# A change to a kernel

A Trainium2 kernel in Tile. Each change is traced through the code before it is run; then its result is given, and at the end why.

## The inputs

From the reference program:

~~~python
D_MODEL = 2048
BATCH = 1
SEQ = 256
DEPTH = 1
DEC_BATCH = 8
DEC_SEQ = 8
PAST_LEN = 2048
PAGE_SIZE = 128
MIX_WIDTH = D_MODEL
RET_WIDTH = MIX_WIDTH // 2
CONV_WIDTH = MIX_WIDTH - RET_WIDTH
RET_HEADS = 8
RET_DIM = RET_WIDTH // RET_HEADS
RET_CHUNK = 128
CONV_K = 3
ROPE_BASE = 10000.0
N_MEM = 256
XA_HEADS = 4
XA_DIM = D_MODEL // XA_HEADS
D_FF = -(-8 * D_MODEL // (3 * 256)) * 256
IN_COLS = 4 * RET_WIDTH + 3 * CONV_WIDTH
RMS_EPS = 1e-6
GN_EPS = 1e-5
kernel_name = "hybrid_retention_shortconv_memxattn_step"
_drawn_inputs = setup_inputs
def setup_inputs(seed: int = 0) -> dict:
    key = jax.random.key(seed)
    ks = jax.random.split(key, 24)
    f32 = jnp.float32
    def nrm(k, shape, scale=1.0):
        return jax.random.normal(k, shape, f32) * scale
    def gain(k, shape):
        return 1.0 + 0.05 * jax.random.normal(k, shape, f32)
    return {
        "x_prompt": nrm(ks[0], (BATCH, SEQ, D_MODEL)),
        "x_sample": nrm(ks[1], (DEC_BATCH, DEC_SEQ, D_MODEL)),
        "mem_prompt": nrm(ks[2], (BATCH, N_MEM, D_MODEL)),
        "state_ret": nrm(ks[3], (DEPTH, DEC_BATCH, RET_HEADS, RET_DIM, RET_DIM)),
        "state_conv": nrm(ks[4], (DEPTH, DEC_BATCH, CONV_K - 1, CONV_WIDTH)),
        "cache_mem_k": nrm(ks[5], (DEPTH, DEC_BATCH, N_MEM, XA_HEADS, XA_DIM)),
        "cache_mem_v": nrm(ks[6], (DEPTH, DEC_BATCH, N_MEM, XA_HEADS, XA_DIM)),
        "ln_mix_g": gain(ks[7], (DEPTH, D_MODEL)),
        "w_in": nrm(ks[8], (DEPTH, D_MODEL, IN_COLS), D_MODEL ** -0.5),
        "conv_w": nrm(ks[9], (DEPTH, CONV_K, CONV_WIDTH), CONV_K ** -0.5),
        "ret_gn_g": gain(ks[10], (DEPTH, RET_WIDTH)),
        "w_mix_out": nrm(ks[11], (DEPTH, MIX_WIDTH, D_MODEL), MIX_WIDTH ** -0.5),
        "ln_mem_g": gain(ks[12], (DEPTH, D_MODEL)),
        "ln_xa_g": gain(ks[13], (DEPTH, D_MODEL)),
        "w_xq": nrm(ks[14], (DEPTH, D_MODEL, D_MODEL), D_MODEL ** -0.5),
        "w_mk": nrm(ks[15], (DEPTH, D_MODEL, D_MODEL), D_MODEL ** -0.5),
        "w_mv": nrm(ks[16], (DEPTH, D_MODEL, D_MODEL), D_MODEL ** -0.5),
        "w_xo": nrm(ks[17], (DEPTH, D_MODEL, D_MODEL), D_MODEL ** -0.5),
        "ln_ffn_g": gain(ks[18], (DEPTH, D_MODEL)),
        "w_gate": nrm(ks[19], (DEPTH, D_MODEL, D_FF), D_MODEL ** -0.5),
        "w_up": nrm(ks[20], (DEPTH, D_MODEL, D_FF), D_MODEL ** -0.5),
        "w_down": nrm(ks[21], (DEPTH, D_FF, D_MODEL), D_FF ** -0.5),
        "final_g": gain(ks[22], (D_MODEL,)),
    }
def setup_inputs(seed=0):
    import zlib
    import numpy as np
    out = dict(_drawn_inputs(seed))
    spreads = {}
    factors = {'ret_gn_g': 3.284, 'ln_xa_g': 8.0, 'ln_ffn_g': 2.779}
    for name, (base, spread) in spreads.items():
        noise = np.random.default_rng([zlib.crc32(name.encode()), seed]).standard_normal(out[name].shape)
        drawn = base * np.exp(spread * noise) if base else spread * noise
        out[name] = __import__('jax').numpy.asarray(drawn.astype(out[name].dtype))
    for name, factor in factors.items():
        out[name] = (out[name] * factor).astype(out[name].dtype)
    return out
~~~

## The kernel

This version passes the check below. Parts that the changes do not touch are left out, as marked.

~~~python
from collections import deque
from contextlib import ExitStack
import numpy as np
import concourse.bass as bass
import concourse.tile as tile
from concourse import mybir
from concourse.masks import make_identity
from concourse._compat import with_exitstack
F32 = mybir.dt.float32
F32R = mybir.dt.float32r
AF = mybir.ActivationFunctionType
ALU = mybir.AluOpType
AX = mybir.AxisListType
ENG = mybir.EngineType
PSUM = bass.MemoryType.PSUM
P = 128
D = 2048
KT = D // P
TP = 256
NB, TS = 8, 8
T = TP + NB * TS
NM = 256
H, HD = 8, 128
RW = H * HD
XH, XD = 4, 512
DFF = 5632
PAST = 2048
EPS = 1e-6
GEPS = 1e-5
PADDED = 3 * P
PHASES = ((0, 8), (8, 7), (15, 7))
X_COLS = (256, 256, 512, 512, 512)
RATE_RET, RATE_XQ, RATE_KV = 0.45, 1.0, 1.0
PACE = 5
LN_MIX, LN_MEM, LN_XA, LN_FFN, LN_OUT, GN_G, CONV_W = 0, 16, 32, 48, 64, 80, 88
N_ROWS = 112
def decays():
    h = np.arange(H, dtype=np.float32)
    return np.log((1.0 - 2.0 ** (-5.0 - h)).astype(np.float32)).astype(np.float64)
def shape_constants():
    half = HD // 2
    inv = (10000.0 ** (-np.arange(half) / half)).astype(np.float32)
    pos = np.concatenate([np.arange(TP), np.tile(PAST + np.arange(TS), NB)]).astype(np.float32)
    ang = (inv[:, None] * pos[None, :]).astype(np.float64)
    cos, sin = np.cos(ang), np.sin(ang)
    rot = np.stack([np.concatenate([cos, cos]), np.concatenate([-sin, sin])], 1)
    lg = decays()
    scale = HD ** -0.5
    i = np.arange(TP)
    rel = i[None, :] - i[:, None]
    row = np.arange(P)
    b = 2 * (row // 32) + (row % 32) // TS
    t = row % TS
    real = row % 32 < 2 * TS
    rel_s = t[None, :] - t[:, None]
    live_s = real[:, None] & real[None, :] & (b[:, None] == b[None, :]) & (rel_s >= 0)
    ret = np.zeros((H, P, 772))
    for h in range(H):
        g = lg[h]
        full = np.where(rel >= 0, np.exp(np.maximum(rel, 0) * g), 0.0) * scale
        ret[h, :, 0:256] = full[0:P]
        ret[h, :, 256:384] = full[P:, P:]
        ret[h, :, 384:512] = np.where(live_s, np.exp(np.maximum(rel_s, 0) * g), 0.0) * scale
        for p in range(2):
            mine = real & (b % 2 == p)
            ret[h, :, 512 + P * p:640 + P * p] = np.where(mine, np.exp((t + 1) * g), 0.0)[None, :]
            ret[h, :, 768 + p] = np.exp((TP - 1 - P * p - row) * g) * scale
            ret[h, :, 770 + p] = np.where(mine, np.exp((TS - 1 - t) * g), 0.0) * scale
    own = np.stack([real & (b % 2 == p) for p in range(2)], 1)
    return rot.astype(np.float32), ret.astype(np.float32), own.astype(np.float32)
class Weights:
    def __init__(self, nc, raw_pool, part_pool, plan, load_ahead, split_ahead):
        self.nc, self.raw_pool, self.part_pool, self.plan = nc, raw_pool, part_pool, plan
        self.load_ahead, self.split_ahead = load_ahead, split_ahead
        self.raw, self.parts, self.subs = {}, {}, []
        for n, (w, k0, kc, c0, cc) in enumerate(plan):
            step = max(1, 512 // cc)
            for s in range(0, kc, step):
                self.subs.append((n, s, min(step, kc - s)))
        self.loaded = self.split = self.used = 0
    def load_to(self, n):
        while self.loaded < min(n, len(self.plan)):
            w, k0, kc, c0, cc = self.plan[self.loaded]
            raw = self.raw_pool.tile([P, kc, cc], F32, tag="w_raw", name=f"w_raw{self.loaded}")
            self.nc.sync.dma_start(
                out=raw,
                in_=w[k0 * P:(k0 + kc) * P, c0:c0 + cc].rearrange("(k p) c -> p k c", p=P),
            )
            self.raw[self.loaded] = raw
            self.loaded += 1
    def split_to(self, n):
        while self.split < min(n, len(self.subs)):
            c, s, kc = self.subs[self.split]
            self.load_to(c + 1 + self.load_ahead)
            cc = self.plan[c][4]
            src = self.raw[c][:, s:s + kc, :]
            hi = self.part_pool.tile([P, kc, cc], F32R, tag="w_hi", name=f"w_hi{self.split}")
            lo = self.part_pool.tile([P, kc, cc], F32R, tag="w_lo", name=f"w_lo{self.split}")
            self.nc.scalar.copy(out=hi, in_=src)
            self.nc.vector.tensor_tensor(out=lo, in0=src, in1=hi.bitcast(F32), op=ALU.subtract)
            self.parts[self.split] = (hi, lo)
            self.split += 1
    def next(self):
        n = self.used
        self.used += 1
        self.split_to(n + 1 + self.split_ahead)
        c, s, kc = self.subs[n]
        hi, lo = self.parts.pop(n)
        return self.plan[c][1] + s, kc, hi, lo
@with_exitstack
def step_kernel(ctx, tc, a, o):
    nc = tc.nc
    V, S, G, PE, DMA, OUT = nc.vector, nc.scalar, nc.gpsimd, nc.tensor, nc.sync, nc.gpsimd
    lg = decays()
    ctx.enter_context(tc.manual_schedule(engines={ENG.PE, ENG.Activation, ENG.DVE}))
    const = ctx.enter_context(tc.tile_pool(name="const", bufs=1))
    state = ctx.enter_context(tc.tile_pool(name="state", bufs=1))
    wraw = ctx.enter_context(tc.tile_pool(name="wraw", bufs=4))
    wpart = ctx.enter_context(tc.tile_pool(name="wpart", bufs=5))
    small = ctx.enter_context(tc.tile_pool(name="small", bufs=2))
    psacc = ctx.enter_context(tc.tile_pool(name="psacc", bufs=4, space=PSUM))
    psmix = ctx.enter_context(tc.tile_pool(name="psmix", bufs=4, space=PSUM))
    count = [0]
    def uid(s):
        count[0] += 1
        return f"{s}_{count[0]}"
    def acc_tile():
        return psacc.tile([P, 512], F32, tag="acc", name=uid("acc"))
    def mix_tile():
        return psmix.tile([P, 512], F32, tag="mix", name=uid("mix"))
    def mm3(out, ah, al, bh, bl, start, stop):
        PE.matmul(out, ah, bh, start=start, stop=False)
        PE.matmul(out, ah, bl, start=False, stop=False)
        PE.matmul(out, al, bh, start=False, stop=stop)
# ... lines 135 to 156 left out
    for p0, npair in PHASES:
# ... lines 158 to 160 left out
        for g in range(8):
            k, left = 2 * p0, 2 * npair
            while left:
                n = min(4, left)
                plan.append((w_down, k, n, 256 * g, 256))
                k, left = k + n, left - n
# ... lines 167 to 169 left out
    def tick(rate):
        credit[0] = min(credit[0] + rate, max(2.0, rate))
        while credit[0] >= 1.0 and background:
            try:
                next(background[0])
            except StopIteration:
                background.popleft()
            else:
                credit[0] -= 1.0
    def drain():
        while background:
            credit[0] = 1.0
            tick(0.0)
    ident = const.tile([P, P], F32, name="ident")
    make_identity(nc, ident)
    ones = const.tile([P, P], F32, name="ones")
    V.memset(ones, 1.0)
    mean_col = const.tile([P, 1], F32, name="mean_col")
    V.memset(mean_col, 1.0 / D)
    neg_half = const.tile([P, 4], F32, name="neg_half")
    V.memset(neg_half, -0.5)
    gains = const.tile([P, N_ROWS], F32, name="gains")
    x_res = state.tile([P, KT, T], F32, name="x_res")
    a_hi = state.tile([P, KT, T], F32R, name="a_hi")
    a_lo = state.tile([P, KT, T], F32R, name="a_lo")
    def gain(base, k):
        return gains[:, base + k:base + k + 1]
    def split_gain(hi, lo, src, g):
        S.activation(out=hi, in_=src, func=AF.Copy, scale=g)
        V.scalar_tensor_tensor(out=lo, in0=src, scalar=g, in1=hi.bitcast(F32), op0=ALU.mult,
                               op1=ALU.subtract)
    def split(hi, lo, src):
        S.copy(out=hi, in_=src)
        V.tensor_tensor(out=lo, in0=src, in1=hi.bitcast(F32), op=ALU.subtract)
    def inv_root(out, var, eps):
        n = var.shape[-1]
        v = small.tile([P, n], F32, tag="inv_root", name=uid("inv_root"))
        V.tensor_scalar(out=v, in0=var, scalar1=eps, scalar2=None, op0=ALU.add)
        G.tensor_tensor(out=out, in0=v, in1=neg_half[:, 0:n], op=ALU.pow)
    def across(dst, cols, scale=None):
        diags = []
        for j in range(3):
            n = min(P, T - P * j)
            diag = small.tile([P, P], F32, tag="diag", name=uid("diag"), bufs=3)
            V.tensor_scalar(out=diag[:n, :n], in0=ident[:n, :n], scalar1=cols[:n, j:j + 1],
                            scalar2=scale, op0=ALU.mult, op1=ALU.bypass if scale is None else ALU.mult)
            diags.append(diag)
        yield
        ps = mix_tile()
        for j, diag in enumerate(diags):
            n = min(P, T - P * j)
            PE.matmul(ps[:, P * j:P * j + n], ones[:n, :], diag[:n, :n], start=True, stop=True)
        S.copy(out=dst, in_=ps[:, 0:T])
    def token_stats(*sqs):
        ps = mix_tile()
        for j in range(3):
            n = min(P, T - P * j)
            for i, sq in enumerate(sqs):
                PE.matmul(ps[:n, j:j + 1], sq[:, P * j:P * j + n], mean_col, start=(i == 0),
                          stop=(i == len(sqs) - 1))
        v = small.tile([P, 3], F32, tag="tok_v", name=uid("tok_v"))
        V.memset(v[64:P, 2:3], 1.0)
        V.tensor_scalar(out=v[:, 0:2], in0=ps[:, 0:2], scalar1=EPS, scalar2=None, op0=ALU.add)
        V.tensor_scalar(out=v[0:64, 2:3], in0=ps[0:64, 2:3], scalar1=EPS, scalar2=None, op0=ALU.add)
        r = small.tile([P, 3], F32, tag="tok_r", name=uid("tok_r"))
        G.tensor_tensor(out=r, in0=v, in1=neg_half[:, 0:3], op=ALU.pow)
        return r
    def add_square(sq, x, first):
        if first:
            S.activation(out=sq, in_=x, func=AF.Square)
        else:
            t = small.tile([P, T], F32, tag="sq_t", name=uid("sq_t"), bufs=1)
            S.activation(out=t, in_=x, func=AF.Square)
            G.tensor_tensor(out=sq, in0=sq, in1=t, op=ALU.add)
    r_tab = const.tile([P, T], F32, name="r_tab")
    sq_sum = const.tile([P, T], F32, name="sq_sum")
    mixer = ExitStack()
    mixc = mixer.enter_context(tc.tile_pool(name="mixc", bufs=1))
    r_sq = mixc.tile([P, T], F32, name="r_sq")
    rot_c = mixc.tile([P, T], F32, name="rot_c")
    rot_s = mixc.tile([P, T], F32, name="rot_s")
    conv0 = mixc.tile([P, 8, 2 * NB], F32, name="conv0")
    loading = ExitStack()
    ld = loading.enter_context(tc.tile_pool(name="ld", bufs=1, side="right"))
    rot = ld.tile([P, 2, T], F32, name="rot")
    conv_buf = ld.tile([2 * NB, RW], F32, name="conv_buf")
    ssq_x = ld.tile([P, 3, len(X_COLS)], F32, name="ssq_x")
    V.memset(ssq_x, 0.0)
    rows = [ld.tile([n, P], F32, name=f"rows{i}") for i, n in enumerate((KT, N_ROWS - KT))]
    DMA.dma_start(out=rows[0], in_=a["ln_mix_g"][0].rearrange("(r c) -> r c", c=P))
    for at, name in ((LN_MEM, "ln_mem_g"), (LN_XA, "ln_xa_g"), (LN_FFN, "ln_ffn_g"),
                     (LN_OUT, "final_g"), (GN_G, "ret_gn_g")):
        src = a[name] if name == "final_g" else a[name][0]
        n = src.shape[0] // P
        OUT.dma_start(out=rows[1][at - KT:at - KT + n, :], in_=src.rearrange("(r c) -> r c", c=P))
    OUT.dma_start(out=rows[1][CONV_W - KT:N_ROWS - KT, :],
                  in_=a["conv_w"][0].rearrange("k (r c) -> (k r) c", c=P))
    x_tok = []
    def load_x():
        c0, cc = sum(X_COLS[:len(x_tok)]), X_COLS[len(x_tok)]
        x = ld.tile([P, 3, cc], F32, name=uid("x_tok"))
        DMA.dma_start(out=x[:, 0:2, :], in_=a["x_prompt"][0].rearrange("(j p) d -> p j d", p=P)
                      [:, :, c0:c0 + cc])
        DMA.dma_start(out=x[0:64, 2, :], in_=a["x_sample"].rearrange("b t d -> (b t) d")
                      [:, c0:c0 + cc])
        x_tok.append(x)
    load_x()
    ws.load_to(1)
    load_x()
    load_x()
    ws.load_to(2)
    load_x()
    ws.load_to(3)
    load_x()
    DMA.dma_start(out=rot, in_=a["rot"])
    DMA.dma_start(out=conv_buf, in_=a["state_conv"][0].rearrange("b k c -> (b k) c"))
    def put_gains(i):
        n0, n = (0, KT) if i == 0 else (KT, N_ROWS - KT)
        ps = mix_tile()
        PE.transpose(ps[:, 0:n], rows[i], ident[0:n, 0:n])
        V.tensor_copy(out=gains[:, n0:n0 + n], in_=ps[:, 0:n])
    def token_squares():
        for c, x in enumerate(x_tok):
            for j in range(3):
                n = min(P, T - P * j)
                junk = ld.tile([P, 512], F32, tag="junk", name=uid("junk"), bufs=2)
                S.activation(out=junk[:n, 0:X_COLS[c]], in_=x[:n, j, :], func=AF.Square,
                             accum_out=ssq_x[:n, j, c:c + 1])
                yield
    def token_tiles(k0):
# ... lines 300 to 303 left out
        for k in (k0, k0 + 1):
            at = P * k - c0
            ps = mix_tile()
            for j in range(3):
                n = min(P, T - P * j)
                PE.transpose(ps[:, P * j:P * j + n], x_tok[c][:n, j, at:at + P], ident[:n, :n])
            made.append(ps)
        for k, ps in zip((k0, k0 + 1), made):
            S.activation(out=a_hi[:, k, :], in_=ps[:, 0:T], func=AF.Copy, scale=gain(LN_MIX, k))
            V.scalar_tensor_tensor(out=a_lo[:, k, :], in0=ps[:, 0:T], scalar=gain(LN_MIX, k),
                                   in1=a_hi[:, k, :].bitcast(F32), op0=ALU.mult, op1=ALU.subtract)
        def keep():
            S.copy(out=x_res[:, k0, :], in_=made[0][:, 0:T])
            V.tensor_copy(out=x_res[:, k0 + 1, :], in_=made[1][:, 0:T])
        return keep
    def token_norms():
        for _ in range(3):
            yield
        s_x = ld.tile([P, 3], F32, name="s_x")
        V.tensor_reduce(out=s_x, in_=ssq_x, axis=AX.X, op=ALU.add)
        V.tensor_scalar(out=s_x, in0=s_x, scalar1=1.0 / D, scalar2=None, op0=ALU.mult)
        r_x = ld.tile([P, 3], F32, name="r_x")
# ... lines 326 to 328 left out
        V.tensor_tensor(out=rot_c, in0=rot[:, 0, :], in1=r_tab, op=ALU.mult)
        V.tensor_tensor(out=rot_s, in0=rot[:, 1, :], in1=r_tab, op=ALU.mult)
        V.tensor_tensor(out=r_sq, in0=r_tab, in1=r_tab, op=ALU.mult)
        yield
    def conv_start():
        put_gains(1)
        yield
        ps = mix_tile()
        for c in range(8):
            PE.transpose(ps[:, 16 * c:16 * c + 16], conv_buf[:, P * c:P * c + P],
                         ident[0:16, 0:16])
        V.tensor_copy(out=conv0, in_=ps[:, 0:P].rearrange("p (c n) -> p c n", n=16))
        yield
    def product(xh, xl, nk, rate, k_first=0):
        acc = [acc_tile() for _ in range(2)]
        continue_product(acc, xh, xl, nk, rate, 0, nk, k_first)
        return acc
    def continue_product(acc, xh, xl, nk, rate, k_from, k_to, k_first=0):
        done = k_from
        while done < k_to:
            k, kc, hi, lo = ws.next()
            for kk in range(kc):
                i = k - k_first + kk
                for j in range(2):
                    mm3(acc[j][:, 0:T], hi[:, kk, P * j:P * j + P], lo[:, kk, P * j:P * j + P],
                        xh[:, i, :], xl[:, i, :], i == 0, i == nk - 1)
            done += kc
            tick(rate)
    def real16(ap):
        return ap.rearrange("p (j r) -> p j r", r=32)[:, :, 0:16]
    def by16(ap):
        return ap.rearrange("p (j r) -> p j r", r=16)
    with tc.tile_pool(name="ret", bufs=2, reuse_waits="tile") as ret:
        def retention_head(h, q, k, v, sg):
            cst = ret.tile([P, 772], F32, tag="ret_c", name=uid("ret_c"), bufs=1)
            DMA.dma_start(out=cst, in_=a["ret"][h])
            s0 = ret.tile([P, NB, HD], F32, tag="s0", name=uid("s0"), bufs=1)
            DMA.dma_start(out=s0, in_=a["state_ret"][0, :, h].rearrange("b d e -> d b e"))
            ps_k, ps_v, ps_s = mix_tile(), mix_tile(), mix_tile()
            for i in range(3):
                PE.transpose(ps_k[:, P * i:P * i + P], k[:, P * i:P * i + P], ident)
            for i in range(3):
                PE.transpose(ps_v[:, P * i:P * i + P], v[:, P * i:P * i + P], ident)
            PE.matmul(ps_s[:, 0:256], k[:, 0:P], q[:, 0:256], start=True, stop=True)
            PE.matmul(ps_s[:, 256:384], k[:, P:256], q[:, P:256], start=True, stop=True)
            PE.matmul(ps_s[:, 384:512], k[:, 256:384], q[:, 256:384], start=True, stop=True)
            v_tok = ret.tile([P, 3, HD], F32, tag="v_tok", name=uid("v_tok"), bufs=1)
            S.copy(out=v_tok, in_=ps_v[:, 0:PADDED].rearrange("p (i e) -> p i e", e=HD))
            k_tok = ret.tile([P, 4, HD], F32, tag="k_tok", name=uid("k_tok"), bufs=1)
            for i in range(4):
                j = min(i, 2)
                S.activation(out=k_tok[:, i, :], in_=ps_k[:, P * j:P * j + P], func=AF.Copy,
                             scale=cst[:, 768 + i:769 + i])
            sc = ret.tile([P, 512], F32, tag="sc", name=uid("sc"), bufs=1)
            V.tensor_tensor(out=sc, in0=ps_s, in1=cst[:, 0:512], op=ALU.mult)
            qm = ret.tile([P, 2, P], F32, tag="qm", name=uid("qm"), bufs=1)
            for p in range(2):
                V.tensor_tensor(out=qm[:, p, :], in0=q[:, 256:384],
                                in1=cst[:, 512 + P * p:640 + P * p], op=ALU.mult)
            yield
            ps_o = mix_tile()
            PE.matmul(ps_o[:, 0:P], sc[:, 0:P], v_tok[:, 0, :], start=True, stop=True)
            PE.matmul(ps_o[:, P:256], sc[:, P:256], v_tok[:, 0, :], start=True, stop=False)
            PE.matmul(ps_o[:, P:256], sc[:, 256:384], v_tok[:, 1, :], start=False, stop=True)
            PE.matmul(ps_o[:, 256:384], sc[:, 384:512], v_tok[:, 2, :], start=True, stop=False,
                      skip_group_check=True)
            for p in range(2):
                for j in range(4):
                    PE.matmul(ps_o[32 * j:32 * j + 32, 256:384], qm[:, p, 32 * j:32 * j + 32],
                              s0[:, 2 * j + p, :], start=False, stop=(p == 1),
                              tile_position=(0, 32 * j), skip_group_check=True)
            st = ret.tile([P, 3, 6], F32, tag="gn_st", name=uid("gn_st"), bufs=1)
            mv = ret.tile([P, 3, 2], F32, tag="gn_mv", name=uid("gn_mv"))
# ... lines 402 to 405 left out
            rs = ret.tile([P, 3], F32, tag="gn_rs", name=uid("gn_rs"))
            inv_root(rs, mv[:, :, 1], GEPS)
            on = ret.tile([P, 3, HD], F32, tag="on", name=uid("on"), bufs=1)
            for i in range(3):
                V.tensor_scalar(out=on[:, i, :], in0=ps_o[:, P * i:P * i + P],
                                scalar1=mv[:, i, 0:1], scalar2=rs[:, i:i + 1],
                                op0=ALU.subtract, op1=ALU.mult)
            yield
            yield
            ps_p = mix_tile()
            PE.matmul(ps_p[:, 0:HD], k_tok[:, 0, :], v_tok[:, 0, :], start=True, stop=False)
            PE.matmul(ps_p[:, 0:HD], k_tok[:, 1, :], v_tok[:, 1, :], start=False, stop=True)
            sp = ret.tile([P, HD], F32, tag="sp", name=uid("sp"), bufs=1)
            S.copy(out=sp, in_=ps_p[:, 0:HD])
            OUT.dma_start(out=o["ret_p"][0, 0, h], in_=sp)
            ps_t = mix_tile()
            for i in range(3):
                PE.transpose(ps_t[:, P * i:P * i + P], on[:, i, :], ident)
            r = ret.tile([P, T], F32, tag="mixed", name=uid("mixed"))
            V.scalar_tensor_tensor(out=r[:, 0:TP], in0=ps_t[:, 0:TP], scalar=gain(GN_G, h),
                                   in1=sg[:, 0:TP], op0=ALU.mult, op1=ALU.mult)
            V.scalar_tensor_tensor(out=by16(r[:, TP:T]), in0=real16(ps_t[:, TP:PADDED]),
                                   scalar=gain(GN_G, h), in1=by16(sg[:, TP:T]), op0=ALU.mult,
                                   op1=ALU.mult)
            split(b_hi[:, h, :], b_lo[:, h, :], r)
            yield
            ps_n = [mix_tile() for _ in range(4)]
            for p in range(2):
                for j in range(4):
                    PE.matmul(ps_n[j][:, P * p:P * p + P], k_tok[32 * j:32 * j + 32, 2 + p, :],
                              v_tok[32 * j:32 * j + 32, 2, :], start=True, stop=True,
                              tile_position=(32 * j, 0))
            sn = ret.tile([P, NB, HD], F32, tag="sn", name=uid("sn"), bufs=1)
            for j in range(4):
                V.scalar_tensor_tensor(
                    out=sn[:, 2 * j:2 * j + 2, :], in0=s0[:, 2 * j:2 * j + 2, :],
                    scalar=float(np.exp(TS * lg[h])),
                    in1=ps_n[j][:, 0:256].rearrange("p (b e) -> p b e", e=HD),
                    op0=ALU.mult, op1=ALU.add)
            OUT.dma_start(out=o["ret_s"][0, :, h].rearrange("b d e -> d b e"), in_=sn)
            yield
        def rotated(acc, name):
            made, out = [], []
            for ps in acc:
                sw = ret.tile([P, T], F32, tag="sw", name=uid("sw"))
                S.copy(out=sw[0:64, :], in_=ps[64:P, 0:T])
                S.copy(out=sw[64:P, :], in_=ps[0:64, 0:T])
                t1 = ret.tile([P, T], F32, tag="t1", name=uid("t1"))
                V.tensor_tensor(out=t1, in0=ps[:, 0:T], in1=rot_c, op=ALU.mult)
                G.tensor_tensor(out=sw, in0=sw, in1=rot_s, op=ALU.mult)
                r = ret.tile([P, PADDED], F32, tag=name, name=uid(name), bufs=4)
                G.memset(r[:, TP:PADDED], 0.0)
                made.append((r, t1, sw))
                out.append(r)
            def sums():
                yield
                for r, t1, sw in made:
                    V.tensor_tensor(out=r[:, 0:TP], in0=t1[:, 0:TP], in1=sw[:, 0:TP], op=ALU.add)
                    V.tensor_tensor(out=real16(r[:, TP:PADDED]), in0=by16(t1[:, TP:T]),
                                    in1=by16(sw[:, TP:T]), op=ALU.add)
                yield
            background.appendleft(sums())
            return out
        def first_product(acc):
            ps = mix_tile()
            for _ in range(6):
                PE.matmul(ps[:, 0:P], ones, ones, start=True, stop=True)
            S.copy(out=gains[:, 0:1], in_=ones[:, 0:1])
            put_gains(0)
            ws.split_ahead = 1
# ... lines 476 to 489 left out
        for pair in range(4):
# ... lines 491 to 499 left out
            else:
                q = rotated(product(a_hi, a_lo, KT, RATE_RET), "q")
                k_acc = product(a_hi, a_lo, KT, RATE_RET)
            k = rotated(k_acc, "k")
            v, sg = [], []
            for ps in product(a_hi, a_lo, KT, RATE_RET):
                r = ret.tile([P, PADDED], F32, tag="v", name=uid("v"), bufs=4)
# ... lines 507 to 511 left out
            for ps in product(a_hi, a_lo, KT, RATE_RET):
                r = ret.tile([P, T], F32, tag="sg", name=uid("sg"), bufs=4)
# ... lines 514 to 517 left out
            if pair == 0:
                loading.close()
                hold_b = ctx.enter_context(tc.tile_pool(name="hold_b", bufs=1, side="right",
                                                        reuse_waits="tile"))
                b_hi = hold_b.tile([P, KT, T], F32R, name="b_hi")
                b_lo = hold_b.tile([P, KT, T], F32R, name="b_lo")
# ... lines 524 to 527 left out
        def tail_of(c, u):
            ends = ret.tile([P, 18], F32, tag="ends", name=uid("ends"))
# ... lines 530 to 536 left out
            tail = ret.tile([18, P], F32, tag="tail", name=uid("tail"))
# ... lines 538 to 543 left out
        def taps(c, u, us, r):
            rs = r[:, TP:T].rearrange("p (b t) -> p b t", t=TS)
            for n in range(3):
                w = gain(CONV_W, 8 * n + c)
                for dst, src in ((r[:, 0:TP], u[:, n:n + TP]), (rs, us[:, :, n:n + TS])):
                    if n == 0:
                        V.tensor_scalar(out=dst, in0=src, scalar1=w, scalar2=None, op0=ALU.mult)
                    else:
                        V.scalar_tensor_tensor(out=dst, in0=src, scalar=w, in1=dst, op0=ALU.mult,
                                               op1=ALU.add)
            V.tensor_tensor(out=r, in0=r, in1=r_tab, op=ALU.mult)
            yield
        for pair in range(4):
            cg = []
            for ps in product(a_hi, a_lo, KT, 1.0):
                r = ret.tile([P, T], F32, tag="sg", name=uid("cg"), bufs=4)
# ... lines 560 to 562 left out
            for i, ps in enumerate(product(a_hi, a_lo, KT, 1.0)):
                c = 2 * pair + i
                u = ret.tile([P, n_u], F32, tag="u", name=uid("u"))
# ... lines 566 to 569 left out
                V.tensor_tensor(out=u[:, 2:2 + TP], in0=ps[:, 0:TP], in1=cg[i][:, 0:TP],
                                op=ALU.mult)
                V.tensor_tensor(out=us[:, :, 2:TS + 2],
                                in0=ps[:, TP:T].rearrange("p (b t) -> p b t", t=TS),
                                in1=cg[i][:, TP:T].rearrange("p (b t) -> p b t", t=TS),
                                op=ALU.mult)
                r = ret.tile([P, T], F32, tag="q", name=uid("cv"), bufs=4)
# ... lines 577 to 579 left out
            for i, ps in enumerate(product(a_hi, a_lo, KT, 1.0)):
                r = ret.tile([P, T], F32, tag="mixed", name=uid("mixed"))
# ... lines 582 to 585 left out
    def residual(g, acc, base, hi, lo):
        for i, ps in enumerate(acc):
            m = 2 * g + i
            V.tensor_tensor(out=x_res[:, m, :], in0=x_res[:, m, :], in1=ps[:, 0:T], op=ALU.add)
            if base is not None:
                split_gain(hi[:, m, :], lo[:, m, :], x_res[:, m, :], gain(base, m))
                add_square(sq_sum, x_res[:, m, :], m == 0)
    def norm_table(scale=None):
        for _ in range(3):
            yield
        r = token_stats(sq_sum)
        for _ in range(2):
            yield
        yield from across(r_tab, r, scale)
        yield
    for g in range(8):
        residual(g, product(b_hi, b_lo, KT, 0.25), LN_XA, a_hi, a_lo)
    background.append(norm_table(XD ** -0.5))
    with tc.tile_pool(name="att", bufs=1, reuse_waits="tile") as att:
        q_p = att.tile([P, KT, TP], F32, name="q_p")
        q_s = att.tile([P, KT, 80], F32, name="q_s")
        G.memset(q_s[:, :, 64:80], 0.0)
        pts = att.tile([P, 2, 2, P], F32, name="pts")
        r_mem = att.tile([P, 2], F32, name="r_mem")
        ssq_mem = att.tile([P, 2, 4], F32, name="ssq_mem")
# ... lines 611 to 614 left out
        def kv_tile():
            return att.tile([P, 1024], F32, tag="kt", name=uid("kt"), bufs=4)
        def misc_tile():
            return att.tile([P, 512], F32, tag="misc", name=uid("misc"), bufs=2)
        mem_tok = []
        for half in range(2):
            for j in range(2):
                t = kv_tile()
                DMA.dma_start(out=t, in_=a["mem_prompt"][0, P * j:P * j + P,
                                                         1024 * half:1024 * half + 1024])
                mem_tok.append(t)
        own = att.tile([P, 2], F32, name="own")
        DMA.dma_start(out=own, in_=a["own"])
        G.memset(pts, 0.0)
        def memory_tiles():
            for _ in range(3):
                fetch_keys()
            for c in range(8):
                half, at = c // 4, 256 * (c % 4)
                ps = mix_tile()
                for i in range(2):
                    for j in range(2):
                        PE.transpose(ps[:, 256 * i + P * j:256 * i + P * j + P],
                                     mem_tok[2 * half + j][:, at + P * i:at + P * i + P], ident)
                for i in range(2):
                    k = 2 * c + i
                    split_gain(mem_hi[:, k, :], mem_lo[:, k, :], ps[:, 256 * i:256 * i + 256],
                               gain(LN_MEM, k))
                yield
                j, at = c % 4 // 2, 512 * (c % 2)
                S.activation(out=misc_tile(), in_=mem_tok[2 * half + j][:, at:at + 512],
                             func=AF.Square, accum_out=ssq_mem[:, j, 2 * half + c % 2:2 * half + c % 2 + 1])
                yield
            s_mem = att.tile([P, 2], F32, name="s_mem")
            V.tensor_reduce(out=s_mem, in_=ssq_mem, axis=AX.X, op=ALU.add)
            V.tensor_scalar(out=s_mem, in0=s_mem, scalar1=1.0 / D, scalar2=None, op0=ALU.mult)
            inv_root(r_mem, s_mem, EPS)
            yield
        key_order = deque((h, 2 * j + p) for h in range(XH) for p in range(2) for j in range(4))
        keys = deque()
        def fetch_keys():
            if not key_order:
                return
            h, b = key_order.popleft()
            src = a["cache_mem_k"][0, b, :, h]
            t = att.tile([P, 8, P], F32, tag="keys", name=uid("keys"), bufs=3)
            for i in range(4):
                DMA.dma_start(out=t[32 * i:32 * i + 32],
                              in_=src[:, P * i:P * i + P].rearrange("(n q) d -> q n d", q=32))
            keys.append(t)
        def load_values(h, p):
            tiles = []
            for j in range(4):
                t = kv_tile().rearrange("p (n d) -> p n d", d=XD)
                DMA.dma_start(out=t, in_=a["cache_mem_v"][0, 2 * j + p, :, h]
                              .rearrange("(n p) d -> p n d", p=P))
                tiles.append(t)
            return tiles
        def transposes(kv):
            ps = mix_tile()
            for d in range(2):
                for n in range(2):
                    PE.transpose(ps[:, NM * d + P * n:NM * d + P * n + P],
                                 kv[:, n, P * d:P * d + P], ident)
            return ps
        def exponents(ps, tag):
            sv = ps.rearrange("p (t n) -> p t n", n=NM)
            mx = att.tile([P, 2], F32, tag="mx" + tag, name=uid("mx"))
            V.tensor_reduce(out=mx, in_=sv, axis=AX.X, op=ALU.max, negate=True)
            e = misc_tile().rearrange("p (t n) -> p t n", n=NM)
            sm = att.tile([P, 2], F32, tag="sm" + tag, name=uid("sm"))
            for i in range(2):
                S.activation(out=e[:, i, :], in_=sv[:, i, :], func=AF.Exp, bias=mx[:, i:i + 1],
                             scale=1.0, accum_out=sm[:, i:i + 1])
            rc = att.tile([P, 2], F32, tag="rc" + tag, name=uid("rc"))
            V.reciprocal(out=rc, in_=sm)
            return e, rc
        def part(ap, r, p):
            return ap.rearrange("p (j r) -> p j r", r=r)[:, :, 8 * p:8 * p + 8]
        def sample_head(h):
            ss = mix_tile()
            for p in range(2):
                kts = []
# ... lines 698 to 705 left out
                for d in range(4):
                    for j in range(4):
                        PE.matmul(ss[32 * j:32 * j + 32, NM * p:NM * p + NM]
                                  .rearrange("q (n c) -> q n c", c=32),
                                  q_s[:, 4 * h + d, 16 * j:16 * j + 32], kts[j][:, :, d, :],
                                  start=(d == 0), stop=(d == 3), tile_position=(0, 32 * j),
                                  skip_group_check=True)
            vs = load_values(h, 0)
            e, rc = exponents(ss, "s")
            V.tensor_tensor(out=rc, in0=rc, in1=own, op=ALU.mult)
            V.tensor_scalar(out=e[:, 0, :], in0=e[:, 0, :], scalar1=rc[:, 0:1], scalar2=None,
                            op0=ALU.mult)
            V.scalar_tensor_tensor(out=e[:, 0, :], in0=e[:, 1, :], scalar=rc[:, 1:2],
                                   in1=e[:, 0, :], op0=ALU.mult, op1=ALU.add)
            for _ in range(3):
                yield
            ps = mix_tile()
            for n in range(2):
                PE.transpose(ps[:, P * n:P * n + P], e[:, 0, P * n:P * n + P], ident)
            for p in range(2):
                for n in range(2):
                    V.tensor_copy(out=part(pts[:, n, p, :], 32, p),
                                  in_=part(ps[:, P * n:P * n + P], 32, p))
            for _ in range(2):
                yield
            os = mix_tile()
            for p in range(2):
                for n in range(2):
                    for j in range(4):
                        PE.matmul(os[32 * j:32 * j + 32, :], pts[:, n, p, 32 * j:32 * j + 32],
                                  vs[j][:, n, :], start=(p == 0 and n == 0),
                                  stop=(p == 1 and n == 1), tile_position=(0, 32 * j),
                                  skip_group_check=True)
                if p == 0:
                    vs = load_values(h, 1)
                    for _ in range(PACE):
                        yield
            osb = misc_tile()
            S.copy(out=osb, in_=os)
            yield
            if xq_done:
# ... lines 747 to 750 left out
        def sample_outputs(h, osb):
            ps = mix_tile()
            for d in range(4):
                PE.transpose(ps[:, P * d:P * d + P], osb[:, P * d:P * d + P], ident)
            for d in range(4):
                m = 4 * h + d
                split(by16(a_hi[:, m, TP:T]), by16(a_lo[:, m, TP:T]),
                      real16(ps[:, P * d:P * d + P]))
            yield
        prompt_pt = {}
        def prompt_scores(h, kp):
# ... lines 762 to 788 left out
            pt = [att.tile([P, 2, TP], F32R, tag=f"pt{i}", name=uid("pt")) for i in range(2)]
# ... lines 790 to 829 left out
        for h in range(XH):
            if h > 1:
                background.append(sample_head(h))
            for dst, prompt_part in ((o["mk"], prompt_scores), (o["mv"], prompt_values)):
# ... lines 834 to 840 left out
                kv = att.tile([P, 2, XD], F32, tag="kv", name=uid("kv"), bufs=1)
# ... lines 842 to 855 left out
    with tc.tile_pool(name="ffn", bufs=2, reuse_waits="tile") as ffn:
        y = ffn.tile([P, 3, D], F32, name="y", bufs=1)
        for n, (p0, npair) in enumerate(PHASES):
            last = n == len(PHASES) - 1
            for pair in range(npair):
                gate = []
                for ps in product(b_hi, b_lo, KT, 1.0):
                    g = ffn.tile([P, T], F32, tag="gate", name=uid("gate"), bufs=4)
                    V.tensor_tensor(out=g, in0=ps[:, 0:T], in1=r_tab, op=ALU.mult)
                    s = ffn.tile([P, T], F32, tag="silu", name=uid("silu"), bufs=4)
# ... lines 866 to 872 left out
            for g in range(8):
# ... lines 874 to 878 left out
                xg = [ffn.tile([P, T], F32, tag="xg", name=uid("xg")) for _ in ms]
# ... lines 880 to 882 left out
                for m in ms:
                    if g < 7:
                        add_square(sq_sum, x_res[:, m, :], m == 0)
                    else:
                        t = ffn.tile([P, T], F32, tag="gate", name=uid("sq"), bufs=4)
                        S.activation(out=t, in_=x_res[:, m, :], func=AF.Square)
                        sqs.append(t)
                def out_tiles(ms=ms, xg=xg):
                    for _ in range(2):
                        yield
                    for m, t in zip(ms, xg):
                        ps = mix_tile()
                        for j in range(3):
                            n = min(P, T - P * j)
                            PE.transpose(ps[:n, P * j:P * j + P], t[:, P * j:P * j + n], ident)
                        V.tensor_copy(out=y[:, 0:2, P * m:P * m + P],
                                      in_=ps[:, 0:256].rearrange("p (j d) -> p j d", d=P))
                        S.copy(out=y[0:64, 2, P * m:P * m + P], in_=ps[0:64, 256:384])
                        yield
# ... lines 902 to 914 left out
_INS = ["x_prompt", "x_sample", "mem_prompt", "state_ret", "state_conv", "cache_mem_k",
# ... lines 916 to 918 left out
_OUTS = [
# ... lines 920 to 923 left out
def kernel(**inputs):
# ... lines 925 to 930 left out
    for name, v in given.items():
        arrays[f"in_{name}_dram"] = v
        ins[name] = nc.dram_tensor(f"in_{name}_dram", v.shape, mybir.dt.from_np(v.dtype),
                                   kind="ExternalInput").ap()
    for name, shape in _OUTS:
        outs[name] = nc.dram_tensor(f"out_{name}_dram", shape, F32, kind="ExternalOutput").ap()
# ... lines 937 to 941 left out
~~~

## The check

Each version is built for the chip and then run in the instruction-level simulator with its race detector on. The run must end, and the outputs must be finite and agree with the reference within bounds. A version can fail by a data race, a semaphore race, a deadlock, NaN or inf, wrong values, a read of memory that it has not written, or a refusal by the build. The simulator fills memory that was never written with NaN and refuses most reads of bytes that still belong to an earlier tile. Tile gives a tile its slot at its first write; tiles of one tag take their slots in the order in which the code first writes them, while other ready work may be reordered; a deadlock over slots is found when the kernel is built.

## Change 1, to the kernel above

~~~diff
--- before.py
+++ after.py
@@ -54,7 +54,7 @@
     real = row % 32 < 2 * TS
     rel_s = t[None, :] - t[:, None]
     live_s = real[:, None] & real[None, :] & (b[:, None] == b[None, :]) & (rel_s >= 0)
-    ret = np.zeros((H, P, 772))
+    ret = np.zeros((H, P, 771))
     for h in range(H):
         g = lg[h]
         full = np.where(rel >= 0, np.exp(np.maximum(rel, 0) * g), 0.0) * scale
@@ -65,8 +65,9 @@
             mine = real & (b % 2 == p)
             ret[h, :, 512 + P * p:640 + P * p] = np.where(mine, np.exp((t + 1) * g), 0.0)[None, :]
             ret[h, :, 768 + p] = np.exp((TP - 1 - P * p - row) * g) * scale
-            ret[h, :, 770 + p] = np.where(mine, np.exp((TS - 1 - t) * g), 0.0) * scale
-    own = np.stack([real & (b % 2 == p) for p in range(2)], 1)
+        ret[h, :, 770] = np.exp((TS - 1 - t) * g) * scale
+    own = np.stack([real & (b % 2 == p) for p in range(2)]
+                   + [(row % 32 // TS == n) & (row < 96) for n in range(4)], 1)
     return rot.astype(np.float32), ret.astype(np.float32), own.astype(np.float32)
 class Weights:
     def __init__(self, nc, raw_pool, part_pool, plan, load_ahead, split_ahead):
@@ -189,6 +190,7 @@
     neg_half = const.tile([P, 4], F32, name="neg_half")
     V.memset(neg_half, -0.5)
     gains = const.tile([P, N_ROWS], F32, name="gains")
+    own = const.tile([P, 6], F32, name="own")
     x_res = state.tile([P, KT, T], F32, name="x_res")
     a_hi = state.tile([P, KT, T], F32R, name="a_hi")
     a_lo = state.tile([P, KT, T], F32R, name="a_lo")
@@ -282,6 +284,7 @@
     ws.load_to(3)
     load_x()
     DMA.dma_start(out=rot, in_=a["rot"])
+    OUT.dma_start(out=own, in_=a["own"])
     DMA.dma_start(out=conv_buf, in_=a["state_conv"][0].rearrange("b k c -> (b k) c"))
     def put_gains(i):
         n0, n = (0, KT) if i == 0 else (KT, N_ROWS - KT)
@@ -359,26 +362,41 @@
     def by16(ap):
         return ap.rearrange("p (j r) -> p j r", r=16)
     with tc.tile_pool(name="ret", bufs=2, reuse_waits="tile") as ret:
+        def stacked(x, g):
+            x = x[:, TP:PADDED].rearrange("p (j r) -> p j r", r=32)[:, 2 * g:2 * g + 2, 0:16]
+            return x.unsqueeze(1).to_broadcast([P, 4, 2, 16])
         def retention_head(h, q, k, v, sg):
-            cst = ret.tile([P, 772], F32, tag="ret_c", name=uid("ret_c"), bufs=1)
+            cst = ret.tile([P, 771], F32, tag="ret_c", name=uid("ret_c"), bufs=1)
             DMA.dma_start(out=cst, in_=a["ret"][h])
             s0 = ret.tile([P, NB, HD], F32, tag="s0", name=uid("s0"), bufs=1)
             DMA.dma_start(out=s0, in_=a["state_ret"][0, :, h].rearrange("b d e -> d b e"))
-            ps_k, ps_v, ps_s = mix_tile(), mix_tile(), mix_tile()
-            for i in range(3):
+            ps_k, ps_v, ps_s, ps_w = [mix_tile() for _ in range(4)]
+            for i in range(2):
                 PE.transpose(ps_k[:, P * i:P * i + P], k[:, P * i:P * i + P], ident)
+                PE.transpose(ps_k[:, 256 + P * i:384 + P * i], stacked(k, i), ident)
             for i in range(3):
                 PE.transpose(ps_v[:, P * i:P * i + P], v[:, P * i:P * i + P], ident)
+            for i in range(2):
+                PE.transpose(ps_w[:, P * i:P * i + P], stacked(v, i), ident)
             PE.matmul(ps_s[:, 0:256], k[:, 0:P], q[:, 0:256], start=True, stop=True)
             PE.matmul(ps_s[:, 256:384], k[:, P:256], q[:, P:256], start=True, stop=True)
             PE.matmul(ps_s[:, 384:512], k[:, 256:384], q[:, 256:384], start=True, stop=True)
             v_tok = ret.tile([P, 3, HD], F32, tag="v_tok", name=uid("v_tok"), bufs=1)
             S.copy(out=v_tok, in_=ps_v[:, 0:PADDED].rearrange("p (i e) -> p i e", e=HD))
-            k_tok = ret.tile([P, 4, HD], F32, tag="k_tok", name=uid("k_tok"), bufs=1)
-            for i in range(4):
-                j = min(i, 2)
-                S.activation(out=k_tok[:, i, :], in_=ps_k[:, P * j:P * j + P], func=AF.Copy,
+            k_tok = ret.tile([P, 2, HD], F32, tag="k_tok", name=uid("k_tok"), bufs=1)
+            for i in range(2):
+                S.activation(out=k_tok[:, i, :], in_=ps_k[:, P * i:P * i + P], func=AF.Copy,
                              scale=cst[:, 768 + i:769 + i])
+            k_st = ret.tile([P, 2, HD], F32R, tag="k_st", name=uid("k_st"), bufs=1)
+            v_st = ret.tile([P, 2, HD], F32R, tag="v_st", name=uid("v_st"), bufs=1)
+            kw, vw = (t.rearrange("p (g d) -> p g d", d=HD) for t in (ps_k[:, 256:512], ps_w[:, 0:256]))
+            dec = cst[:, 770:771]
+            S.activation(out=k_st, in_=kw, func=AF.Copy, scale=dec)
+            S.copy(out=v_st, in_=vw)
+            V.scalar_tensor_tensor(out=k_st[64:96], in0=kw[64:96], scalar=dec[64:96],
+                                   in1=k_st[64:96].bitcast(F32), op0=ALU.mult, op1=ALU.subtract)
+            V.tensor_tensor(out=v_st[32:64], in0=vw[32:64], in1=v_st[32:64].bitcast(F32),
+                            op=ALU.subtract)
             sc = ret.tile([P, 512], F32, tag="sc", name=uid("sc"), bufs=1)
             V.tensor_tensor(out=sc, in0=ps_s, in1=cst[:, 0:512], op=ALU.mult)
             qm = ret.tile([P, 2, P], F32, tag="qm", name=uid("qm"), bufs=1)
@@ -428,20 +446,22 @@
                                    scalar=gain(GN_G, h), in1=by16(sg[:, TP:T]), op0=ALU.mult,
                                    op1=ALU.mult)
             split(b_hi[:, h, :], b_lo[:, h, :], r)
-            yield
-            ps_n = [mix_tile() for _ in range(4)]
-            for p in range(2):
-                for j in range(4):
-                    PE.matmul(ps_n[j][:, P * p:P * p + P], k_tok[32 * j:32 * j + 32, 2 + p, :],
-                              v_tok[32 * j:32 * j + 32, 2, :], start=True, stop=True,
-                              tile_position=(32 * j, 0))
+            v_own = []
+            for g in range(2):
+                t = ret.tile([P, 4, HD], F32R, tag="v_own", name=uid("v_own"))
+                V.tensor_tensor(out=t, in0=v_st.bitcast(F32)[:, g:g + 1, :].to_broadcast([P, 4, HD]),
+                                in1=own[:, 2:6].unsqueeze(2).to_broadcast([P, 4, HD]), op=ALU.mult)
+                v_own.append(t)
+            yield
             sn = ret.tile([P, NB, HD], F32, tag="sn", name=uid("sn"), bufs=1)
-            for j in range(4):
-                V.scalar_tensor_tensor(
-                    out=sn[:, 2 * j:2 * j + 2, :], in0=s0[:, 2 * j:2 * j + 2, :],
-                    scalar=float(np.exp(TS * lg[h])),
-                    in1=ps_n[j][:, 0:256].rearrange("p (b e) -> p b e", e=HD),
-                    op0=ALU.mult, op1=ALU.add)
+            for g in range(2):
+                ps_n = mix_tile()
+                PE.matmul(ps_n, k_st[:, g, :], v_own[g].rearrange("p n e -> p (n e)"), start=True,
+                          stop=True)
+                V.scalar_tensor_tensor(out=sn[:, 4 * g:4 * g + 4, :], in0=s0[:, 4 * g:4 * g + 4, :],
+                                       scalar=float(np.exp(TS * lg[h])),
+                                       in1=ps_n.rearrange("p (n e) -> p n e", e=HD), op0=ALU.mult,
+                                       op1=ALU.add)
             OUT.dma_start(out=o["ret_s"][0, :, h].rearrange("b d e -> d b e"), in_=sn)
             yield
         def rotated(acc, name):
@@ -623,8 +643,6 @@
                 DMA.dma_start(out=t, in_=a["mem_prompt"][0, P * j:P * j + P,
                                                          1024 * half:1024 * half + 1024])
                 mem_tok.append(t)
-        own = att.tile([P, 2], F32, name="own")
-        DMA.dma_start(out=own, in_=a["own"])
         G.memset(pts, 0.0)
         def memory_tiles():
             for _ in range(3):
@@ -712,7 +730,7 @@
                                   skip_group_check=True)
             vs = load_values(h, 0)
             e, rc = exponents(ss, "s")
-            V.tensor_tensor(out=rc, in0=rc, in1=own, op=ALU.mult)
+            V.tensor_tensor(out=rc, in0=rc, in1=own[:, 0:2], op=ALU.mult)
             V.tensor_scalar(out=e[:, 0, :], in0=e[:, 0, :], scalar1=rc[:, 0:1], scalar2=None,
                             op0=ALU.mult)
             V.scalar_tensor_tensor(out=e[:, 0, :], in0=e[:, 1, :], scalar=rc[:, 1:2],
~~~

### Trace

1. Hunks in order.
 - `ret` narrows from 772 to 771 columns: column 770 becomes one unmasked decay, and 771 goes. `own` in `shape_constants` grows from 2 to 6 columns.
 - `own` moves from pool `att` to `const` as `[P, 6]`, loaded by `OUT.dma_start`.
 - `stacked` is new: a broadcast view, `[P, 4, 2, 16]`.
 - `retention_head`: four mix tiles at once (`ps_w` added); `k_tok` has 2 slices; new tags `k_st`, `v_st` (bufs=1) and `v_own` (pool default 2).
 - State update: eight tiled matmuls into four `ps_n` banks become two full-array matmuls into two banks.
 - `att` loses its `own`; `sample_head` reads `own[:, 0:2]`.

2. Constants. `ret[h, :, 770]` sits in the `h` loop after the `p` loop, once per head, with `t = row % 8`. The columns written are 0:512, 512:768, 768, 769 and 770, so all 771 are filled. Readers of columns 768 to 770 are `cst[:, 768 + i:769 + i]` for i = 0, 1, plus `cst[:, 770:771]`. Column 771 had one reader, the `for i in range(4)` loop, which is now `range(2)`. The `cst` tile and the slice `a["ret"][h]` agree at 771 wide, provided the array shape feeds `dram_tensor`, which `v.shape` does.

3. Row meaning of `stacked`. For g = 0, columns j = 0, 1 of the padded sample part and their first 16 columns are taken, and repeated 4 times: 4·2·16 = 128. Transposed row = 32n + 16jj + r. Batch is 2(2g+jj) + r//8, hence 4g + (row%32)//8, and time is row%8. For g = 1 and row 95: copy 2, remainder 31, batch 4+3 = 7, time 7. Column 770 gives exp(0)·scale there, as wanted. Row 0 gives time 0 and exp(7g)·scale.

4. Are pad columns read unset? `stacked` takes only `0:16` of each 32. For `k`, `rotated` memsets `TP:PADDED` and `sums` fills `real16`. The fill of `v` is among unseen lines, but the kept `PE.transpose(ps_v...)` over all three blocks already needs those bytes.

5. Stacked product by copy. `S.activation(out=k_st...)` puts k_hi in all rows, then `k_st[64:96]` becomes `kw*dec - hi`, the low part. `v_st` gets v_hi, then `v_st[32:64]` becomes low. Rows 0–31: hi·hi; 32–63: hi·lo; 64–95: lo·hi; 96–127: hi·hi again. Would the last copy double the result? `(row < 96)` zeroes the mask in `own[:, 2:6]`, so `v_own` is 0 there and both factors are finite. The three terms are those of `mm3`; only lo·lo is dropped.

6. Which batch lands where? `v_own[g]` has `[row, n, e] = v_st[row, g, e] * (row%32//8 == n)`. The matmul against `k_st[:, g, :]` gives `[d, 128n + e]`, summed over batch 4g+n. The output is `sn[:, 4 * g:4 * g + 4, :]`, with `s0` at the same indices and decay `exp(TS * lg[h])`. For g = 0, n = 0 this is batch 0; for g = 1, n = 3, batch 7. The old map put batch 2j+p at `sn[2j+p]`, so the two agree.

7. PSUM ranges. `ps_k` transposes cover 0:128, 256:384, 128:256, 384:512. `kw` reads 256:512 and `vw` reads `ps_w[:, 0:256]`: all written. Each `ps_n` is 512 fp32, 2048 bytes, exactly one bank. Transposes sharing a bank clear has_written bits, but none of them accumulates, so no sum is lost.

8. Do S and V meet in one bank? S reads `ps_k` for `k_tok` and `k_st`; V's read of `kw[64:96]` also takes `k_st` as `in1`, so it follows S. Meanwhile S reads `ps_w`, another bank. V's read of `vw[32:64]` likewise follows S's write of `v_st`. Tile tracks both dependencies.

9. Slots of `mix`, bufs=4. Stage one opens four tiles: first writes go `ps_k`, `ps_v`, `ps_w`, `ps_s`. Could PE wait for a tile whose reader is queued later? Earlier background steps read their mix tiles before yielding, as in `across` and the previous head's stages. `token_tiles` holds two until `keep`, whose call is unseen, but it belongs to the token loading ahead of head 0. The old stage four opened four at once too. Within stage one, PE needs none of this stage's results to finish writing. In the last stage, `ps_n` for g = 1 needs only an older bank freed. No wait circle forms on the printed lines.

10. Operand legality. V's two partial subtractions have one PSUM input and one SBUF input, on start partitions 64/64 and 32/32, with scalar `dec[64:96]` also at 64. The Trainium skill allows VectorE at most one PSUM tensor input, and that holds here. In-place writing is element for element. `v_own` has two SBUF inputs, both from partition 0, so the differing-quadrant hang does not apply. Matmul operands `k_st` and `v_own` are both F32R, the same pair type as in `mm3`, and the mask multiply by 0 or 1 is exact.

11. The transpose input has a partition dim and three free dims, one of step 0. The Trainium skill's SBUF page describes an engine operand as a 4-D pattern with partitions from dim 0, and this fits: later steps stay in the row. Whether the builder's `transpose` insists on a two-dimensional input is not shown, so that remains a risk.

12. `own`. Its only writer is the `OUT.dma_start` placed before any head; readers are the `v_own` multiply and `own[:, 0:2]`, both through the const tile. `const` outlives both pools, and no later assignment shadows the name.

13. Reuse. `v_own` makes two tiles per head with two slots; the next head's pair waits for the matmuls, which come earlier in PE order. `k_st` and `v_st` have one slot; the next head's writes come after their last readers. `k_tok` slices 2 and 3 have no reader left.

14. Space, bytes per partition while `ret` and `hold_b` are both open. const ≈4128, state 61440, `wpart` 20480, small ≈3008, mixc 4352, `hold_b` 40960; `wraw` 16384 if every chunk is like the printed `w_down` (4·256·4·4). That is 150752. The printed `ret` tags:
 - `ret_c` 3104, `s0` 4096, `v_tok` 1536, `k_tok`/`k_st`/`v_st` 3072, `v_own` 4096, `sc` 2048, `qm` 1024
 - gn 224, `on` 1536, `sp` 512, `mixed` 2560, `sn` 4096, `sw`+`t1` 5120
 - `q`/`k`/`v` 18432, `sg` 5120, `ends`/`tail` 1216, `u` about 2752
 
 These make about 60544. The total is near 211296 against about 212,800 (about 208 KiB): it fits by about 1.5 KB. The growth is about 5 KB. Unseen tags or chunk shapes could alter this, so the sum cannot be finished.

15. Weighing. Arithmetic, indices, order and banks close on printed lines. The riskiest new access is the step-0 `stacked` transpose feeding `k_st`, closed in value by the `row < 96` mask and the batch map of step 6. What remains is a build refusal, over space or operand shape. A pass is the forecast.

Verdict before the run: it passes the check (chance of passing: 77 in 100).

### Result

The version was refused by the build.

~~~text
AssertionError: matmul: the stationary operand (lhsT) lowers to [[384, 128], [0, 4], [32, 2], [1, 16]], which must be a [K, M] pattern with exactly one free dimension (got 4 dims including the partition dim); slice or rearrange lhsT so its free dims merge (the compiler back end: "RHS AP can only have one free dimension")
  line 347, in product: continue_product(acc, xh, xl, nk, rate, 0, nk, k_first)
  line 359, in continue_product: tick(rate)
  line 175, in tick: next(background[0])
  line 376, in retention_head: PE.transpose(ps_k[:, 256 + P * i:384 + P * i], stacked(k, i), ident)
~~~

## Trying a fix

The build refuses `PE.transpose(ps_k[:, 256 + P * i:384 + P * i], stacked(k, i), ident)`: its input is the stationary operand, which may have one free dimension. `stacked` gives three: `[0, 4]` for the copies, `[32, 2]` for two 32-column blocks, `[1, 16]` for their real columns. The total of 4 includes the partition pair `[384, 128]`. Step 0 repeats and the gap after 16 columns cannot merge. The change introduced both `stacked` transposes; the one with `stacked(v, i)` has the same slip. Step 11 left this open as a risk. A repair has to supply 128 adjacent columns per group, in the same order. A copy on `V` may read the pattern. Four groups of 128 fill 2048 bytes, exactly the slot of tag `sc`, which holds no live tile between the previous head's score products and this head's `sc` write, so no new space is taken.

~~~diff
--- before.py
+++ after.py
@@ -371,12 +371,17 @@
             s0 = ret.tile([P, NB, HD], F32, tag="s0", name=uid("s0"), bufs=1)
             DMA.dma_start(out=s0, in_=a["state_ret"][0, :, h].rearrange("b d e -> d b e"))
+            stk = ret.tile([P, 4, P], F32, tag="sc", name=uid("stk"), bufs=1)
+            for n, x in enumerate((k, v)):
+                for i in range(2):
+                    V.tensor_copy(out=stk[:, 2 * n + i, :].rearrange("p (n j r) -> p n j r", j=2, r=16),
+                                  in_=stacked(x, i))
             ps_k, ps_v, ps_s, ps_w = [mix_tile() for _ in range(4)]
             for i in range(2):
                 PE.transpose(ps_k[:, P * i:P * i + P], k[:, P * i:P * i + P], ident)
-                PE.transpose(ps_k[:, 256 + P * i:384 + P * i], stacked(k, i), ident)
+                PE.transpose(ps_k[:, 256 + P * i:384 + P * i], stk[:, i, :], ident)
             for i in range(3):
                 PE.transpose(ps_v[:, P * i:P * i + P], v[:, P * i:P * i + P], ident)
             for i in range(2):
-                PE.transpose(ps_w[:, P * i:P * i + P], stacked(v, i), ident)
+                PE.transpose(ps_w[:, P * i:P * i + P], stk[:, 2 + i, :], ident)
             PE.matmul(ps_s[:, 0:256], k[:, 0:P], q[:, 0:256], start=True, stop=True)
             PE.matmul(ps_s[:, 256:384], k[:, P:256], q[:, P:256], start=True, stop=True)
~~~

Each transpose now reads 128 adjacent columns, and the row order is unchanged. `stk` is first written before `sc` under the same tag; its last readers are transposes that wait only for `V` copies queued ahead of the `sc` write, so no wait circle forms. The slot keeps its 2048 bytes. The refusal may have hidden another: the space total of step 14 rests on left-out lines, and the broadcast operands of `v_own` are new. Neither looks likely, so a pass is favoured. Chance of passing: 80 in 100.

The patched version passed the check.

The pass confirms that adjacent columns cure the fault; the patched version was not run on a chip. The batch map and full-array products stay. The price is four extra `V` copies that wait for the previous `sc` tile's readers. The `v` half was not tested alone. The forecast's "wait only for `V` copies" is false: those transposes also need a free bank for `ps_k` or `ps_w`. Its "has to supply 128 adjacent columns" is stricter than the message, which asks for exactly one free dimension and does not ask that its step be 1.

## Why change 1 failed

The deciding rule comes from the build: a stationary operand is `[K, M]` with one free dimension. The Trainium skill's TensorE page gives a transpose as `out = in.T @ identity` and a matmul as `lhsT.T @ rhs`, so the data is the stationary side. Before the change, `retention_head` transposed slices such as `k[:, P * i:P * i + P]`, each a single run of 128.

On a chip. The build refuses this version, so no program exists and nothing reaches a chip.

The trace in hindsight. Step 11 stood at the right line and asked the right question, then left it as a risk. It held the access against the SBUF page's general operand layout ("this fits"), without asking which matmul operand the data becomes.

The printed code held a hint: the other printed transposes take a single free run, such as `x_tok[c][:n, j, at:at + P]` and `kv[:, n, P * d:P * d + P]`. The multi-dimensional `kts[j][:, :, d, :]` in `sample_head` is the moving operand. This contrast makes the limit suspect; it does not prove it.

Step 10 is headed operand legality yet covers no transpose, and step 15 closed the access by its values, which say nothing about its shape.

Step 14's sum recounts correctly, 150752 + 60544 = 211296. The patched version keeps that total, since `stk` takes the slot of `sc`, and the build accepted it; the pass does not check the shares that step 14 gave to single tags.

To carry over. When a change feeds a broadcast or strided view to `PE.transpose` or to a matmul's stationary side, write out its [step, count] pairs and check that the free dimensions merge into one. A general operand layout does not settle the limit of that particular operand.
